# A change to a kernel

A Trainium2 kernel in raw Bass. Each change is traced through the code before it is run; then its result is given, and at the end why.

## The inputs

From the reference program:

~~~python
D_MODEL = 1024
BATCH = 1
SEQ = 2048
DEPTH = 1
HEAD_DIM = 64
ROPE_THETA = 10000.0
RMS_EPS = 1e-6
NEG_INF = -1e30
DIL_PAIRS = ((128, 1), (512, 4), (2048, 16))
DIL_HEADS = 4
DIL_TOTAL_HEADS = len(DIL_PAIRS) * DIL_HEADS
DIL_W = DIL_TOTAL_HEADS * HEAD_DIM
DIL_BLOCK = 64
SWA_Q_HEADS = 8
SWA_KV_HEADS = 2
SWA_WINDOW = 128
SWA_BLOCK = 128
SWA_QW = SWA_Q_HEADS * HEAD_DIM
SWA_KVW = SWA_KV_HEADS * HEAD_DIM
N_BRANCHES = 2
IN_SPLITS = tuple(int(v) for v in np.cumsum([DIL_W, DIL_W, DIL_W, SWA_QW, SWA_KVW, SWA_KVW, D_MODEL]))
IN_WIDTH = 3 * DIL_W + SWA_QW + 2 * SWA_KVW + N_BRANCHES * D_MODEL
MOE_GROUPS = 4
EXPERTS_PER_GROUP = 8
N_EXPERTS = MOE_GROUPS * EXPERTS_PER_GROUP
TOP_K = 2
D_EXPERT = 512
MOE_BLOCK = 128
N_MOD = 6
kernel_name = 'hybrid_dilated_swa_hmoe_adaln_encoder'
_drawn_inputs = setup_inputs
def setup_inputs(seed: int = 0) -> dict:
    key = jax.random.key(seed)
    ks = jax.random.split(key, 20)
    f32 = jnp.float32
    nrm = lambda k, shape, fan: jax.random.normal(k, shape, f32) * (fan ** -0.5)
    L, D = DEPTH, D_MODEL
    return {
        'x': jax.random.normal(ks[0], (BATCH, SEQ, D), f32),
        'c': jax.random.normal(ks[1], (BATCH, D), f32),
        'positions': jnp.broadcast_to(jnp.arange(SEQ, dtype=jnp.int32), (BATCH, SEQ)),
        'w_ada': nrm(ks[2], (L, D, N_MOD * D), D),
        'b_ada': 0.02 * jax.random.normal(ks[3], (L, N_MOD * D), f32),
        'g_mix': 1.0 + 0.05 * jax.random.normal(ks[4], (L, D), f32),
        'w_in': nrm(ks[5], (L, D, IN_WIDTH), D),
        'sink_logits': jax.random.normal(ks[6], (L, SWA_Q_HEADS), f32),
        'w_branch_a': nrm(ks[7], (L, DIL_HEADS * HEAD_DIM, D), DIL_HEADS * HEAD_DIM),
        'w_branch_b': nrm(ks[8], (L, SWA_QW, D), SWA_QW),
        'w_out': nrm(ks[9], (L, D, D), D),
        'g_ffn': 1.0 + 0.05 * jax.random.normal(ks[10], (L, D), f32),
        'w_group': nrm(ks[11], (L, D, MOE_GROUPS), D),
        'b_group': 0.01 * jax.random.normal(ks[12], (L, MOE_GROUPS), f32),
        'w_route': nrm(ks[13], (L, D, N_EXPERTS), D),
        'b_route': 0.01 * jax.random.normal(ks[14], (L, N_EXPERTS), f32),
        'w_expert_gate': nrm(ks[15], (L, N_EXPERTS, D, D_EXPERT), D),
        'w_expert_up': nrm(ks[16], (L, N_EXPERTS, D, D_EXPERT), D),
        'w_expert_down': nrm(ks[17], (L, N_EXPERTS, D_EXPERT, D), D_EXPERT),
        'g_final': 1.0 + 0.05 * jax.random.normal(ks[18], (D,), f32),
    }
def setup_inputs(seed=0):
    import zlib
    import numpy as np
    out = dict(_drawn_inputs(seed))
    spreads = {}
    factors = {'sink_logits': 8.0, 'b_group': 3.189, 'b_route': 3.824}
    for name, (base, spread) in spreads.items():
        noise = np.random.default_rng([zlib.crc32(name.encode()), seed]).standard_normal(out[name].shape)
        drawn = base * np.exp(spread * noise) if base else spread * noise
        out[name] = __import__('jax').numpy.asarray(drawn.astype(out[name].dtype))
    for name, factor in factors.items():
        out[name] = (out[name] * factor).astype(out[name].dtype)
    return out
~~~

## The kernel

This version passes the check below. Parts that the changes do not touch are left out, as marked.

~~~python
import numpy as np
import concourse.bass as bass
from concourse import mybir
from contextlib import ExitStack
F32 = mybir.dt.float32
F32R = mybir.dt.float32r
BF16 = mybir.dt.bfloat16
F16 = mybir.dt.float16
I32 = mybir.dt.int32
ALU = mybir.AluOpType
ACT = mybir.ActivationFunctionType
AX = mybir.AxisListType
ds = bass.ds
P = 128
SEQ = 2048
D = 1024
KD = D // P
TT = SEQ // P
HD = 64
HALF = HD // 2
DILATIONS = (1, 4, 16)
DIL_HEADS = 4
SWA_HEADS = 8
SCALE = HD ** -0.5
EPS = 1e-6
NEG = -1e30
THETA = 10000.0
N_MOD = 6
E = 32
GROUPS = 4
PER_GROUP = E // GROUPS
DE = 512
KE = DE // P
BLK = 128
MAX_BLOCKS = SEQ * 2 // BLK + E
CHUNK = 512
PAD_ROWS = P
ROUND = 4
ROUNDS = SEQ // P // ROUND
FIRST_MOD = 4
LAG = ROUND + 1
RING = 6
PIECES = KD + KE
assert PIECES == 2 * RING
MOD_CHUNKS = N_MOD * D // CHUNK
MOD_HALVES = 2 * FIRST_MOD
MOD_LOADS = MOD_HALVES // 4
LATE_CHUNKS = MOD_CHUNKS - FIRST_MOD
LATE = LATE_CHUNKS * KD
OUT_LOADS = KD // 4
PASSES = 8
PASS_COLS = 384
TILES_PER_GROUP = 2 * TT
PIECE = PASS_COLS // 2
SWA_T0 = 3 * TILES_PER_GROUP
STEPS = 4 * TILES_PER_GROUP
STAT = HD + 2
OUT_K = 6
GATE_COLS = KD * 2 * P + OUT_K * P
CHUNKS = SEQ // CHUNK
TILES = CHUNK // P
NJOBS = 6
def wait(eng, sem, n):
    if not (isinstance(n, int) and n <= 0):
        eng.wait_ge(sem, n)
class Chain:
    def __init__(self, eng, sem):
        self.eng, self.sem, self.n = eng, sem, 0
    def __call__(self, ins):
        ins.then_inc(self.sem, 1)
        self.n = self.n + 1
        return ins
    def join(self):
        wait(self.eng, self.sem, self.n)
def two_pi_parts():
    rest, parts = 2 * np.pi, []
    for bits in (8, 10, 24):
        scale = 2.0 ** (bits - 1 - np.floor(np.log2(rest)))
        parts.append(float(np.float32(np.floor(rest * scale) / scale)))
        rest -= parts[-1]
    return parts
# ... lines 82 to 84 left out
def body(nc, A, out, ctx):
# ... lines 86 to 108 left out
    A1 = keep("A1", [P, KD])
    B1 = keep("B1", [P, KD])
    hT = keep("hT", [P, KD, SEQ])
# ... lines 112 to 238 left out
    both = ug("both", E, BF16)
# ... lines 240 to 288 left out
    bank = [ctx.enter_context(nc.psum_tensor(f"bank{i}", [P, 512], F32)) for i in range(3)]
    S_ps = ctx.enter_context(nc.psum_tensor("S_ps", [P, 2, 512], F32))
    E_ps = ctx.enter_context(nc.psum_tensor("E_ps", [P, 2, 512], F32))
    O_ps = ctx.enter_context(nc.psum_tensor("O_ps", [P, 512], F32))
    PS = [bank[0], bank[1], bank[2], S_ps[:, 0, :], S_ps[:, 1, :], E_ps[:, 0, :], E_ps[:, 1, :], O_ps]
    sems = {}
    def sem(name):
        if name not in sems:
            sems[name] = ctx.enter_context(nc.semaphore(name))
        return sems[name]
# ... lines 299 to 374 left out
    def _(sp):
# ... lines 376 to 378 left out
        def ada_half(n):
            j, h = n // 2, n % 2
            wait(sp, sem("mod_mm"), n - 3)
            sp.dma_start(wada[n % 4][:], wv[:, h * (KD // 2):(h + 1) * (KD // 2), j * CHUNK:(j + 1) * CHUNK]).then_inc(sem(f"slot_in{n % 4}"), 16)
        def x_in_round(q):
            for r in range(2):
                wait(sp, sem(f"xn_ready{r}"), ROUND // 2 * (q - 1))
            sp.dma_start(x_round[q % 2][:], xv[:, ROUND * q:ROUND * (q + 1), :]).then_inc(sem(f"x_in{q % 2}"), 16)
        def late_in(m):
            wait(sp, sem("late_added"), m - 1)
            j, k = FIRST_MOD + m // KD, m % KD
            sp.dma_start(late_w[m % 2][:].rearrange("p (a n) -> p a n", a=1), wv[:, k:k + 1, j * CHUNK:(j + 1) * CHUNK]).then_inc(sem(f"late_in{m % 2}"), 16)
        def late_offsets_in(i):
            wait(sp, sem("late_rows"), i)
            j = FIRST_MOD + i
            sp.dma_start(late_bias[:], A["b_ada"][0:1, j * CHUNK:(j + 1) * CHUNK]).then_inc(sem("g_in"), 16)
            if j // 2 == 4:
                sp.dma_start(late_gain[:], A["g_ffn"][0:1, (j % 2) * CHUNK:(j % 2 + 1) * CHUNK]).then_inc(sem("g_in"), 16)
        def late_out(i):
            sp.wait_ge(sem("late_rows"), i + 1)
            j = FIRST_MOD + i
            sp.dma_start(rows_d[j // 2:j // 2 + 1, (j % 2) * CHUNK:(j % 2 + 1) * CHUNK], late_row[:]).then_inc(sem("rows_out"), 16)
        def piece(n, c):
            if not isinstance(n, int) or n >= TT + 2:
                sp.wait_ge(sem("w_lo_ready"), n - 1)
            t = n % TT
            sp.dma_start(w_raw[c][:].rearrange("p (a b m) -> p a b m", a=1, b=1), wq[:, ds(n // TT, 1), ds(t // 2, 1), c * PIECE:(c + 1) * PIECE]).then_inc(sem(f"w_in{c}"), 16)
        sp.dma_start(c_col[:], A["c"].rearrange("a (k p) -> p (a k)", p=P), allow_slow_non_contiguous=True).then_inc(sem("c_in"), 16)
        sp.dma_start(bias_col[:], A["b_ada"][0:1, 0:2 * D].rearrange("a (j p) -> p (a j)", p=P), allow_slow_non_contiguous=True).then_inc(sem("g_in"), 16)
        sp.dma_start(gain_col[:], A["g_mix"][0:1, :].rearrange("a (j p) -> p (a j)", p=P), allow_slow_non_contiguous=True).then_inc(sem("g_in"), 16)
        x_in_round(0)
        pos = A["positions"]
        sp.dma_start(pos_i[:, 0:TT], pos.rearrange("a (t i) -> i (a t)", i=P), allow_slow_non_contiguous=True).then_inc(sem("pos_in"), 16)
        for r in range(4):
            sp.dma_start(pos_i[:, TT + 4 * r:TT + 4 * r + 4], pos.rearrange("a (b i r) -> r i (a b)", i=P, r=4)[r], allow_slow_non_contiguous=True).then_inc(sem("pos_in"), 16)
        sp.dma_start(pos_i[:, 2 * TT:3 * TT], pos.rearrange("a (i r) -> i (a r)", i=P)).then_inc(sem("pos_in"), 16)
        sp.dma_start(sink_bc[:], A["sink_logits"][0:1, :].broadcast_to([P, SWA_HEADS])).then_inc(sem("pos_in"), 16)
        for n in range(MOD_HALVES):
            ada_half(n)
        x_in_round(1)
        for h in range(2):
            rows = slice(h * (KD // 2), (h + 1) * (KD // 2))
            sp.dma_start(w_first[:, rows, :].rearrange("p (a k) m -> p a k m", a=1), wq[:, 0:1, rows, :]).then_inc(sem(f"w_in{h}"), 16)
        for n in range(TT, TT + 2):
            piece(n, n % 2)
# ... lines 424 to 429 stand in the diff
            if late_piece(T) is not None and T + 1 < LATE:
                late_in(T + 1)
            if late_piece(T) is not None and T % KD == KD // 2:
                late_offsets_in(T // KD)
            if late_due(T, 4) is not None:
                late_out(late_due(T, 4))
            if g is not None:
                S = T - 3
                s, t = (S // TT) % 2, tile_of(S)
                tok = first_token(g, t)
                for u in units(g):
                    sp.wait_ge(sem("o_done"), unit(g, S, u) + 1)
                    if g < 3:
                        d = dilation(g)
                        dst = o_dil[g:g + 1, ds(tok, P, step=d), ds(s * (2 * STAT), 2 * STAT)]
                        src = o_row[1 - c][u][:].rearrange("p h m -> p (h m)")
                        dst = dst.rearrange("a p m -> (a p) m")
                    else:
                        dst = o_swa[ds(tok, P), ds(s * 256 + u * 128, 128)].rearrange("p (h m) -> p h m", h=2)
                        src = o_row[1 - c][u][:, :, 0:HD]
                    sp.dma_start(dst, src).then_inc(sem(f"o_out{1 - c}{u}"), 16)
            if loads and not (isinstance(T, int) and T + TT + 2 >= PASSES * TT):
                piece(T + TT + 2, c)
        schedule(sp, step)
        for c in range(2):
            sp.wait_ge(sem(f"o_out{c}0"), 16 * STEPS // 2)
            sp.wait_ge(sem(f"o_out{c}1"), 16 * TILES_PER_GROUP // 2)
        gv = A["w_gb"]
        def gate_piece(tile, j, last_use):
            wait(sp, sem("g_lo_ready"), last_use)
            cols = slice(j * (GATE_COLS // 2), (j + 1) * (GATE_COLS // 2))
            sp.dma_start(g_raw[j][:], gv[ds(tile, 1), :, cols].rearrange("a p m -> (a p) m")).then_inc(sem(f"g_in{j}"), 16)
        odv = o_dil.rearrange("g (t p) m -> p t g m", p=P)
        obv = o_swa.rearrange("(t p) m -> p t m", p=P)
        def merge_in(j):
            q, tile = j // TILES, j % TILES
            if j >= 2:
                sp.wait_ge(sem("oT_done"), max(job_of((j - 2) // TILES, (j - 2) % TILES, rows) for rows in "ab"))
# ... lines 468 to 491 left out
        for k in range(KD):
            wait(sp, sem("wo_lo_ready"), k - 3)
# ... lines 494 to 522 left out
        sp.sem_inc(sem("h2_stored"), 1)
# ... lines 524 to 569 left out
        for r in range(ROUND):
            sp.sem_inc(sem(f"out_stored{r}"), 16)
# ... lines 572 to 594 left out
    def _(pool):
# ... lines 596 to 600 left out
                                pattern=[[-1, P]], channel_multiplier=1).then_inc(sem("ident_ready"), 1)
        for k in range(HALF):
            last = nc.gpsimd.memset(invf[:, k:k + 1], float(inv_freq[k]))
        last.then_inc(sem("invf_ready"), 1)
        for m, w, var in ((mask_dil, HD, 4), (mask_swa, P, 3)):
            n = P + 2 * w
            ch(nc.gpsimd.memset(m[:], 0.0))
            ch.join()
            for v in range(var):
                cuts = [(1, -1, 0), (-1, 1, 2 * w)]
                if v in (0, 3):
                    cuts.append((1, 0, -w))
                if v in (2, 3):
                    cuts.append((-1, 0, P + w - 1))
                for step_c, step_i, b in cuts:
                    ch(nc.gpsimd.affine_select(out=m[:, v, :], in_=m[:, v, :], compare_op=ALU.is_ge, fill=NEG, base=b,
                                               pattern=[[step_c, n]], channel_multiplier=step_i))
                    ch.join()
        def tile_src(g, T):
            tok = first_token(g, tile_of(T))
            return hT[:, :, ds(tok, P, step=dilation(g))]
        def lower_tile(T, c, g):
            pool.wait_ge(sem("h_hi_ready"), T + 1)
            nc.gpsimd.tensor_tensor(h_lo[c][:], tile_src(g, T), h_hi[c][:].bitcast(F32), ALU.subtract).then_inc(sem("h_lo_ready"), 1)
        def lower_piece(n, c):
            pool.wait_ge(sem("w_hi_ready"), n + 1)
            k = weight_row(n)
            cols = slice(c * PIECE, (c + 1) * PIECE)
            raw = w_raw[c][:].rearrange("p (a m) -> p a m", a=1)
            nc.gpsimd.tensor_tensor(w_lo[:, ds(k, 1), cols], raw, w_hi[:, ds(k, 1), cols].bitcast(F32), ALU.subtract).then_inc(sem("w_lo_ready"), 1)
        def lower_first(i):
            pool.wait_ge(sem("w_hi_ready"), 4 * (i + 1))
            rows = slice(2 * i, 2 * i + 2)
            nc.gpsimd.tensor_tensor(w_lo[:, rows, :], w_first[:, rows, :], w_hi[:, rows, :].bitcast(F32), ALU.subtract).then_inc(sem("w_lo_ready"), 4)
        for t in range(1, TT, 2):
            pool.wait_ge(sem("rstd"), t // ROUND + 1)
            wait(pool, sem("xT_done"), t - 1)
            nc.gpsimd.tensor_scalar(xn[1][:], x_round[t // ROUND % 2][:, t % ROUND, :], rstd1[:, t % ROUND:t % ROUND + 1], None, ALU.mult).then_inc(sem("xn_ready1"), 1)
# ... lines 639 to 644 stand in the diff
        for t, lo, hi in ((kT_dil, 0, HD), (kT_dil, HD + SEQ, 2 * HD + SEQ), (kT_swa, 0, P), (kT_swa, P + SEQ, 2 * P + SEQ)):
            ch(nc.gpsimd.memset(t[:, lo:hi], 0.0))
        ch(nc.gpsimd.memset(v_dil[0:HD, 0, :], 0.0))
        ch.join()
        ch(nc.gpsimd.memset(v_dil[HD:P, TT, :], 0.0))
        ch.join()
        ch(nc.gpsimd.memset(v_swa[:, 0, :], 0.0))
        nc.gpsimd.memset(v_swa[:, TT + 1, :], 0.0).then_inc(sem("attn_consts"), 1)
        def step(T, c, gs, loads):
            if gs[0] is not None:
                lower_tile(T + 1, 1 - c, gs[0])
            if loads and not (isinstance(T, int) and T + TT >= PASSES * TT):
                lower_piece(T + TT, c)
        schedule(pool, step)
        def lower_gate(n, c):
                for j in range(2):
                    pool.wait_ge(sem("g_hi_ready"), 2 * n + j + 1)
                    cols = slice(j * (GATE_COLS // 2), (j + 1) * (GATE_COLS // 2))
                    nc.gpsimd.tensor_tensor(g_lo[c][:, cols], g_raw[j][:], g_hi[c][:, cols].bitcast(F32), ALU.subtract).then_inc(sem("g_lo_ready"), 1)
        with pool.Fori(0, CHUNKS * KD // 2) as i:
            for c in range(2):
                lower_gate(2 * i + c, c)
        def lower_tile_out(t, c):
            pool.wait_ge(sem("m_hi_ready"), t + 1)
            nc.gpsimd.tensor_tensor(m_lo[c][:], m_in[c][:], m_hi[c][:].bitcast(F32), ALU.subtract).then_inc(sem("m_lo_ready"), 1)
        lower_tile_out(0, 0)
        pool.wait_ge(sem("wo_hi_ready"), 2)
        nc.gpsimd.memset(zero_rows[:], 0.0).then_inc(sem("zero_rows"), 1)
        lower_tile_out(1, 1)
        with pool.Fori(1, TT // 2) as i:
            for c in range(2):
                lower_tile_out(2 * i + c, c)
        pool.wait_ge(sem("logits_ready"), TT)
        exact = dict(allow_small_or_imprecise_dtypes=True)
        ch(nc.gpsimd.iota(iota_e[:], pattern=[[0, TT], [1, E]], base=0, channel_multiplier=0, **exact))
        ch(nc.gpsimd.iota(iota_r[:], pattern=[[1, P]], base=0, channel_multiplier=0, **exact))
        ch(nc.gpsimd.iota(iota_b[:], pattern=[[1, MAX_BLOCKS]], base=0, channel_multiplier=0, **exact))
        ch(nc.gpsimd.iota(flat_id[:], pattern=[[2 * P, TT], [1, 2]], base=-SEQ, channel_multiplier=2, **exact))
        ch(nc.gpsimd.iota(pad_id[:, 0:1], pattern=[[0, 1]], base=2 * SEQ, channel_multiplier=1, **exact))
# ... lines 684 to 692 left out
        def gather_block(g):
            nc.gpsimd.tensor_copy(gi[:], gather_idx[:, ds(g, 1)]).then_inc(sem("gi_ready"), 1)
            pool.wait_ge(sem("gi_ready"), g + 1)
            pool.sem_inc(sem("row_dmas"), 1)
            nc.gpsimd.indirect_dma_start(xg[:], None, h2_d, bass.IndirectOffsetOnAxis(ap=gi[:, 0:1], axis=0)).then_inc(sem("xg_in"), 16)
        def scatter_block(g):
# ... lines 699 to 701 left out
            pool.sem_inc(sem("row_dmas"), 1)
            nc.gpsimd.indirect_dma_start(y_d, bass.IndirectOffsetOnAxis(ap=si[:, 0:1], axis=0), y_sb[:], None).then_inc(sem("y_out"), 16)
        pool.sem_inc(sem("y_free"), 1)
        gather_block(0)
        pool.wait_ge(sem("xgT_done"), 1)
        gather_block(1)
        pool.wait_ge(sem("xgT_done"), 2)
        gather_block(2)
        with pool.Fori(1, total) as g:
            pool.wait_ge(sem("xgT_done"), g + 2)
            gather_block(g + 2)
            scatter_block(g - 1)
            pool.wait_ge(sem("y_out"), 16 * g)
            pool.sem_inc(sem("y_free"), 1)
        scatter_block(total - 1)
        pool.wait_ge(sem("y_out"), 16 * total)
        pool.wait_ge(sem("xg_in"), 16 * (total + 2))
        pool.sem_inc(sem("experts_done"), 1)
    @block.scalar
    def _(act):
        act.wait_ge(sem("c_in"), 16)
        nc.scalar.activation(c_sil[:], c_col[:], ACT.Silu).then_inc(sem("c_silu"), 1)
        def raise_tile(T, c, g):
            tok = first_token(g, tile_of(T))
            nc.scalar.activation(h_hi[c][:], hT[:, :, ds(tok, P, step=dilation(g))], ACT.Copy).then_inc(sem("h_hi_ready"), 1)
        def raise_piece(T, c):
            act.wait_ge(sem(f"w_in{c}"), 16 * (T // 2 + 2))
            n = T + TT
            k = weight_row(n)
            raw = w_raw[c][:].rearrange("p (a m) -> p a m", a=1)
            nc.scalar.activation(w_hi[:, ds(k, 1), c * PIECE:(c + 1) * PIECE], raw, ACT.Copy).then_inc(sem("w_hi_ready"), 1)
        def squares(q):
            act.wait_ge(sem(f"x_in{q % 2}"), 16 * (q // 2 + 1))
            for r in range(ROUND):
                wait(act, sem("sumsq"), ROUND * q + r)
                nc.scalar.activation(sq1[:], x_round[q % 2][:, r, :], ACT.Square, accum_out=ssq1[:, r:r + 1]).then_inc(sem("sumsq"), 1)
            act.wait_ge(sem("meansq"), q + 1)
            nc.scalar.activation(rms1[:], ms1[:], ACT.Sqrt).then_inc(sem("rms"), 1)
        def scale_row(t):
            act.wait_ge(sem("rstd"), t // ROUND + 1)
            wait(act, sem("xT_done"), t - 1)
            nc.scalar.activation(xn[0][:], x_round[t // ROUND % 2][:, t % ROUND, :], ACT.Copy, scale=rstd1[:, t % ROUND:t % ROUND + 1]).then_inc(sem("xn_ready0"), 1)
        def raise_first(i):
# ... lines 745 to 750 stand in the diff
                act.wait_ge(sem("reduced"), 2)
# ... lines 752 to 761 stand in the diff
            act.wait_ge(sem("proj_done"), T + 1)
            wait(act, sem("rot_done"), T)
            t = tile_of(T)
            src = bank[c]
            nq = 256 if g < 3 else 320
            nc.scalar.activation(qk_raw[:, 0:nq], src[:, 0:nq], ACT.Copy)
            if g < 3:
                nc.scalar.activation(v_dil[HD:P, ds(t, 1), :], src[0:HD, 256:384].rearrange("p (a m) -> p a m", a=1), ACT.Copy)
                last = nc.scalar.activation(v_dil[0:HD, ds(t + 1, 1), :], src[HD:P, 256:384].rearrange("p (a m) -> p a m", a=1), ACT.Copy)
            else:
                last = nc.scalar.activation(v_swa[:, ds(t + 1, 1), :], src[:, 320:384].rearrange("p (a m) -> p a m", a=1), ACT.Copy)
            last.then_inc(sem("proj_evicted"), 1)
        def step(T, c, gs, loads):
            if gs[0] is not None:
                raise_tile(T + 1, 1 - c, gs[0])
            if loads and not (isinstance(T, int) and T + TT >= PASSES * TT):
                raise_piece(T, c)
            g2, g3 = gs[3], gs[4]
            def probs_T(u):
                n = unit(g3, T - 3, u)
                act.wait_ge(sem("eT_done"), n + 1)
                w = 256 if g3 < 3 else 384
                src = E_ps[:, 0, :] if g3 < 3 else E_ps[:, :, 0:384]
                if g3 < 3:
                    src = src.rearrange("p (h w) -> p h w", h=2)
                nc.scalar.activation(eT[:, :, 0:w], src, ACT.Copy).then_inc(sem("eT_ready"), 1)
            def exponentials(u):
                n = unit(g2, T - 2, u)
                act.wait_ge(sem("max_ready"), n + 1)
                w = 256 if g2 < 3 else 384
                row = o_row[c][u]
                for h in range(2):
                    last = nc.scalar.activation(e_sb[u][:, h, 0:w], e_sb[u][:, h, 0:w], ACT.Exp, bias=row[:, h, HD:HD + 1],
                                                scale=SCALE, accum_out=row[:, h, HD + 1:HD + 2])
                if g2 == 3:
                    last = nc.scalar.activation(esk[c][u][:], snk[c][u][:], ACT.Exp)
                last.then_inc(sem("exp_done"), 1)
            if g3 is not None:
# ... lines 800 to 814 left out
        def raise_chunk(q, k, cc):
            nc.scalar.activation(x_hi[cc][:, ds(k, 1), :], hT[:, ds(k, 1), ds(q * CHUNK, CHUNK)], ACT.Copy).then_inc(sem("x_hi_ready"), 1)
# ... lines 817 to 820 left out
        def job_out(q, m):
# ... lines 822 to 829 left out
            nc.scalar.activation(dst, PS[job_bank(q, m)][:].rearrange("p (k s) -> p k s", k=dst.shape[1]), ACT.Copy).then_inc(sem("oT_ready"), 1)
# ... lines 831 to 835 left out
        for c in range(2):
            act.sem_inc(sem(f"mT_out{c}"), 16)
# ... lines 838 to 852 left out
        for q in range(CHUNKS):
            more = q + 1 < CHUNKS
            for n in range(KD):
# ... lines 856 to 865 left out
                for j in range(2):
                    last = nc.scalar.activation(sig[:, j, :], PS[4 * c + j][:], ACT.Sigmoid)
# ... lines 868 to 876 left out
        def high_tile(t, c, i):
            act.wait_ge(sem(f"m_in{c}"), 16 * (i + 1))
            wait(act, sem("y_done"), t - 1)
# ... lines 880 to 885 left out
        def evict_tile(t):
            act.wait_ge(sem("h2T_done"), t + 1)
            for j in range(2):
                last = nc.scalar.activation(h2T[:, 4 * j:4 * j + 4, :], PS[4 + j][:].rearrange("p (k s) -> p k s", k=4), ACT.Copy)
# ... lines 890 to 915 left out
        def next_expert_high(g, e):
            wait(act, sem("gu_done"), g)
            for j in range(KD):
                gate_up_high(e + 1, j, j % RING, ring_count(e, j))
        def down_high(g, e, extra=0):
            wait(act, sem("down_done"), g)
# ... lines 922 to 925 left out
        def rows_T(g):
# ... lines 927 to 929 left out
            for j in range(2):
                last = nc.scalar.activation(x_hiT[:, 4 * j:4 * j + 4, :], PS[2 + j][:].rearrange("p (k s) -> p k s", k=4), ACT.Copy)
            last.then_inc(sem("xT_high"), 1)
        def rows_out(g):
            act.wait_ge(sem("down_done"), g + 1)
            act.wait_ge(sem("y_free"), g + 1)
            for j in range(2):
                last = nc.scalar.activation(y_sb[:, j * 512:(j + 1) * 512], PS[4 + j][:], ACT.Copy)
            last.then_inc(sem("y_ready"), 1)
        def block(g):
            act.wait_ge(sem("gu_done"), g + 1)
            wait(act, sem("hT_done"), g)
            nc.scalar.activation(hg[:], PS[0][:], ACT.Silu).then_inc(sem("silu_done"), 1)
# ... lines 943 to 946 left out
            nc.scalar.activation(h_hiT[:], PS[6][:].rearrange("p (k s) -> p k s", k=KE), ACT.Copy).then_inc(sem("hT_high"), 1)
# ... lines 948 to 950 left out
        act.sem_inc(sem("y_ready"), 1)
# ... lines 952 to 968 left out
                    down_high(g, e, 16)
        rows_out(total - 1)
        def weigh(q, r):
            t = ROUND * q + r
            act.wait_ge(sem(f"slot_in{r}"), 16 * (MOD_LOADS + OUT_LOADS) + 32 * (q + 1))
            wait(act, sem(f"out_stored{r}"), 16 * q)
            act.sem_inc(sem("last_waits"), 1)
            w0 = pair_w[:, ds(t, 1), 0:1].rearrange("p a b -> p (a b)")
            nc.scalar.activation(acc_row(t), yp[r][:, 0, :], ACT.Copy, scale=w0).then_inc(sem("first_weighed"), 1)
        def roots(q):
            act.wait_ge(sem("meansq"), ROUNDS + TT + q + 1)
            nc.scalar.activation(rms3[:], ms3[:], ACT.Sqrt).then_inc(sem("rms"), 1)
        def last_round(q, more):
            for r in range(ROUND):
                if r < ROUND - 1:
                    weigh(q, r + 1)
                elif more:
                    weigh(q + 1, 0)
                if r == 0 and not (isinstance(q, int) and q == 0):
                    roots(q - 1)
                t = ROUND * q + r
                wait(act, sem("sumsq"), 2 * TT + t)
                act.wait_ge(sem("acc_ready"), t + 1)
                act.sem_inc(sem("last_waits"), 1)
                nc.scalar.activation(sq3[:], acc_row(t), ACT.Square, accum_out=ssq3[:, r:r + 1]).then_inc(sem("sumsq"), 1)
        weigh(0, 0)
        last_round(0, True)
        with act.Fori(1, TT // ROUND - 1) as q:
            last_round(q, True)
        last_round(TT // ROUND - 1, False)
        roots(TT // ROUND - 1)
    @block.vector
    def _(dve):
        ch = Chain(dve, sem("dve_chain"))
        link = lambda ins: (ch(ins), ch.join())
        def take_columns():
            dve.wait_ge(sem("mod_mm"), MOD_HALVES)
            dve.wait_ge(sem("g_in"), 32)
# ... lines 1007 to 1012 stand in the diff
            dve.wait_ge(sem("rms"), q + 1)
            for r in range(2):
                wait(dve, sem(f"xn_ready{r}"), ROUND // 2 * q)
# ... lines 1016 to 1022 stand in the diff
        dve.wait_ge(sem("pos_in"), 112)
        dve.wait_ge(sem("invf_ready"), 1)
        link(nc.vector.tensor_copy(pos_f[:], pos_i[:]))
        pf = pos_f[:].rearrange("p (t a) -> p t a", a=1).broadcast_to([P, 3 * TT, HALF])
        fr = invf[:].rearrange("p (a f) -> p a f", a=1).broadcast_to([P, 3 * TT, HALF])
        link(nc.vector.tensor_tensor(ang[:], pf, fr, ALU.mult))
        link(nc.vector.tensor_scalar(turn[:], ang[:], float(1 / (2 * np.pi)), MAGIC, ALU.mult, ALU.add))
        row_stats(0)
        link(nc.vector.tensor_scalar(turn[:], turn[:], -MAGIC, None, ALU.add))
        for part in PI2:
            link(nc.vector.scalar_tensor_tensor(ang[:], turn[:], -part, ang[:], ALU.mult, ALU.add))
        lim = 3.1415925
        nc.vector.tensor_scalar(ang[:], ang[:], lim, -lim, ALU.min, ALU.max).then_inc(sem("reduced"), 1)
        dve.wait_ge(sem("reduced"), 1)
        link(nc.vector.scalar_tensor_tensor(turn[:], ang[:], -1.0, ang[:], ALU.mult, ALU.max))
        nc.vector.tensor_scalar(turn[:], turn[:], -1.0, float(np.pi / 2), ALU.mult, ALU.add).then_inc(sem("reduced"), 1)
        link(nc.vector.tensor_scalar(nsink[:], sink_bc[:], -1.0, None, ALU.mult))
        row_stats(1)
        take_columns()
        for t in range(TT):
            take_tile(t)
            if t % ROUND == ROUND - 1 and t // ROUND + 2 < ROUNDS:
                row_stats(t // ROUND + 2)
        dve.wait_ge(sem("attn_consts"), 1)
        dve.wait_ge(sem("angles_ready"), 2)
        def rotary(S, g):
            row = tile_of(S) + (0 if g == 3 else TT * g)
            nh = 4 if g < 3 else 5
            dve.wait_ge(sem("proj_evicted"), S + 1)
            wait(dve, sem("qkT_done"), S)
            cos_b = cos_t[:, ds(row, 1), :].broadcast_to([P, 2 * nh, HALF])
            sin_b = sin_t[:, ds(row, 1), :].broadcast_to([P, nh, HALF])
            raw = qk_raw[:, 0:nh * HD]
            r4 = raw.rearrange("p (h m) -> p h m", h=nh)
            tmp4 = qk_tmp[:, 0:nh * HD].rearrange("p (h m) -> p h m", h=nh)
            nc.vector.tensor_tensor(qk_rot[:, 0:nh * HD].rearrange("p (h m) -> p h m", m=HALF), raw.rearrange("p (h m) -> p h m", m=HALF), cos_b, ALU.mult)
            nc.vector.scalar_tensor_tensor(tmp4[:, :, 0:HALF], r4[:, :, HALF:HD], -1.0, sin_b, ALU.mult, ALU.mult)
            nc.vector.tensor_tensor(tmp4[:, :, HALF:HD], r4[:, :, 0:HALF], sin_b, ALU.mult).then_inc(sem("rot_parts"), 1)
            dve.wait_ge(sem("rot_parts"), S + 1)
            nc.vector.tensor_tensor(qk_rot[:, 0:nh * HD], qk_rot[:, 0:nh * HD], qk_tmp[:, 0:nh * HD], ALU.add).then_inc(sem("rot_done"), 1)
        def late_add(m):
            i, k = m // KD, m % KD
            dve.wait_ge(sem(f"late_in{m % 2}"), 16 * (m // 2 + 1))
            wait(dve, sem("late_added"), m)
            acc, w, by = late_sum[i % 2][:], late_w[m % 2][:], c_sil[:, k:k + 1]
            if k == 0:
                wait(dve, sem("late_mm"), i - 1)
# ... lines 1070 to 1073 left out
        def late_take(i):
# ... lines 1075 to 1077 left out
            wait(dve, sem("rows_out"), 16 * i)
            ins = nc.vector.tensor_tensor(late_row[:], PS[4][0:1, :], late_bias[:], ALU.add)
# ... lines 1080 to 1083 left out
        def step(T, c, gs, loads):
# ... lines 1085 to 1102 left out
            for u in (0, 1):
                if g2 is not None and u in units(g2):
# ... lines 1105 to 1109 left out
                    if g2 < 3:
                        src = S_ps[:, 0, :].rearrange("p (h w) -> p h w", h=2)
                        mk = mask_dil
                    else:
                        src, mk = S_ps[:, :, 0:384], mask_swa
                    m = mk[:, ds(mask_index(g2, tile_of(S)), 1), :].broadcast_to([P, 2, w])
                    nc.vector.tensor_tensor(e, src, m, ALU.add).then_inc(sem("masked"), 1)
# ... lines 1117 to 1119 left out
                    wait(dve, sem("max_ready"), n)
                    nc.vector.tensor_reduce(mx[:], e, AX.X, ALU.max).then_inc(sem("maxed"), 1)
                    dve.wait_ge(sem("maxed"), n + 1)
                    wait(dve, sem(f"o_out{c}{u}"), 8 * (S - c) if u == 0 else 8 * (S - c) - 8 * SWA_T0)
# ... lines 1124 to 1131 left out
                if g3 is not None and u in units(g3):
# ... lines 1133 to 1136 left out
                    src = O_ps[:, 0:P].rearrange("p (h m) -> p h m", h=2)
                    if g3 < 3:
                        nc.vector.tensor_copy(row[:, :, 0:HD], src).then_inc(sem("o_done"), 1)
                    else:
# ... lines 1141 to 1146 left out
                        nc.vector.tensor_tensor(row[:, :, 0:HD], src, rb, ALU.mult).then_inc(sem("o_done"), 1)
# ... lines 1148 to 1154 left out
        def lower_chunk(q, k, cc):
            dve.wait_ge(sem("x_hi_ready"), KD * q + k + 1)
            at = (slice(None), ds(k, 1), ds(q * CHUNK, CHUNK))
            nc.vector.tensor_tensor(hT_lo[at], hT[at], x_hi[cc][:, ds(k, 1), :].bitcast(F32), ALU.subtract).then_inc(sem("x_lo_ready"), 1)
# ... lines 1159 to 1188 left out
        dve.sem_inc(sem("gated"), 2)
# ... lines 1190 to 1194 left out
        for q in range(CHUNKS):
            more = q + 1 < CHUNKS
            for n in range(KD):
# ... lines 1198 to 1204 left out
                nc.vector.tensor_tensor(sig[:, 0, :], sig[:, 0, :], PS[4 * c + 2][:], ALU.mult)
                nc.vector.tensor_tensor(sig[:, 1, :], sig[:, 1, :], PS[4 * c + 3][:], ALU.mult).then_inc(sem("gated"), 1)
# ... lines 1207 to 1214 left out
        def residual(t, c, i):
            dve.wait_ge(sem("y_done"), t + 1)
            wait(dve, sem(f"x1_out{c}"), 32 * i)
            for j in range(2):
                last = nc.vector.tensor_tensor(x1[c][:, j * 512:(j + 1) * 512], PS[2 * c + j][:], gt1b[:, j * 512:(j + 1) * 512], ALU.mult)
# ... lines 1220 to 1231 left out
        def take_logits(t):
            dve.wait_ge(sem("logits_done"), t + 1)
            nc.vector.tensor_copy(logits[:, ds(t, 1), :], PS[6][:, 0:GROUPS + E].rearrange("p (a n) -> p a n", a=1)).then_inc(sem("logits_ready"), 1)
# ... lines 1235 to 1276 left out
        link(nc.vector.tensor_scalar(cnt_i[:], PS[1][:, 0:E], float(BLK - 1), None, ALU.add))
# ... lines 1278 to 1292 left out
        rk = PS[0][:, 0:TT * E].rearrange("p (t e) -> p t e", e=E)
# ... lines 1294 to 1311 left out
        link(nc.vector.tensor_copy(tab[:], PS[2][:, 0:2 * MAX_BLOCKS].rearrange("p (a b) -> p a b", a=2)))
# ... lines 1313 to 1318 left out
        dve.sem_inc(sem("tables_ready"), 1)
# ... lines 1320 to 1330 left out
        def rows_low(g):
            dve.wait_ge(sem("xT_high"), g + 1)
            for j in range(2):
                last = nc.vector.tensor_tensor(x_loT[:, 4 * j:4 * j + 4, :], PS[2 + j][:].rearrange("p (k s) -> p k s", k=4), x_hiT[:, 4 * j:4 * j + 4, :].bitcast(F32), ALU.subtract)
            last.then_inc(sem("xT_ready"), 1)
        def block(g):
            dve.wait_ge(sem("silu_done"), g + 1)
            nc.vector.tensor_tensor(hg[:], hg[:], PS[1][:], ALU.mult).then_inc(sem("h_ready"), 1)
            rows_low(g + 1)
            dve.wait_ge(sem("hT_high"), g + 1)
            nc.vector.tensor_tensor(h_loT[:], PS[6][:].rearrange("p (k s) -> p k s", k=KE), h_hiT[:].bitcast(F32), ALU.subtract).then_inc(sem("hT_ready"), 1)
# ... lines 1342 to 1378 left out
            dve.wait_ge(sem("rstd"), ROUNDS + TT + q + 1)
        def finish(t, r):
            nc.vector.scalar_tensor_tensor(acc_row(t), acc_row(t), rstd3[:, r:r + 1], gfb[:], ALU.mult, ALU.mult).then_inc(sem("out_ready"), 1)
        def last_round(q):
            for r in range(ROUND):
                t = ROUND * q + r
                total_row(q, r)
                if not isinstance(q, int) or t >= ROUND:
                    if r == 0:
                        if not isinstance(q, int) or q > 1:
                            finish(t - LAG, ROUND - 1)
                        means(q - 1)
                    else:
                        if r == 1:
                            inverse_roots(q - 1)
                        finish(t - LAG, r - 1)
        last_round(0)
        last_round(1)
        with dve.Fori(2, TT // ROUND) as q:
            last_round(q)
        finish(TT - LAG, ROUND - 1)
        means(TT // ROUND - 1)
        inverse_roots(TT // ROUND - 1)
        for r in range(ROUND):
            finish(TT - ROUND + r, r)
    @block.tensor
    def _(pe):
        pe.wait_ge(sem("ident_ready"), 1)
        pe.wait_ge(sem("c_silu"), 1)
        def mod_chunk(j):
            for h in range(2):
                n = 2 * j + h
                pe.wait_ge(sem(f"slot_in{n % 4}"), 16 * (n // 4 + 1))
            for c in range(CHUNK // P):
                col = bank[2][:, 4 * j + c:4 * j + c + 1]
                for k in range(KD):
                    w = wada[(2 * j + k // (KD // 2)) % 4][:, k % (KD // 2), c * P:(c + 1) * P]
                    last = nc.tensor.matmul(col, w, c_sil[:, k:k + 1], start=(k == 0), stop=(k == KD - 1))
            last.then_inc(sem("mod_mm"), 2)
# ... lines 1418 to 1423 stand in the diff
        for j in range(FIRST_MOD):
            mod_chunk(j)
            if j == 1:
                turn_first(0)
                turn_first(1)
# ... lines 1429 to 1434 stand in the diff
                for a, (x, w) in enumerate(((h_hi, w_hi), (h_hi, w_lo), (h_lo, w_hi))):
                    last = nc.tensor.matmul(bank[c][:, 0:PASS_COLS].rearrange("p (a m) -> p a m", a=1), x[c][:, k, :], w[:, ds(row + k, 1), :], start=(k == 0 and a == 0), stop=(k == KD - 1 and a == 2))
            if ks[-1] == KD - 1:
                last.then_inc(sem("proj_done"), 1)
        def step(T, c, gs, loads):
            g, g1, g2, g3 = gs[1], gs[2], gs[3], gs[4]
            if g is not None:
                pe.wait_ge(sem("h_lo_ready"), T + 1)
                pe.wait_ge(sem("w_lo_ready"), TT * (T // TT) + TT)
                wait(pe, sem("proj_evicted"), T - 1)
                project(T, c, g, (0, 1, 2, 3))
            if late_due(T, 2) is not None:
                i = late_due(T, 2)
                pe.wait_ge(sem("late_added"), KD * (i + 1))
                wait(pe, sem("late_rows"), i)
                nc.tensor.matmul(PS[4][0:1, :], ones_col[:], late_sum[i % 2][:], start=True, stop=True).then_inc(sem("late_mm"), 1)
            if g1 is not None:
                pe.wait_ge(sem("rot_done"), T)
                tb = bank[2]
                if g1 < 3:
                    nc.tensor.transpose(tb[:, 0:P], qk_rot[:, 0:P], ident[:])
                    last = nc.tensor.transpose(tb[:, P:2 * P], qk_rot[:, P:2 * P], ident[:])
                else:
                    nc.tensor.transpose(tb[:, 0:P], qk_rot[:, 0:P], ident[:])
                    nc.tensor.transpose(tb[:, P:2 * P], qk_rot[:, P:2 * P], ident[:])
                    last = nc.tensor.transpose(tb[0:HD, 2 * P:3 * P], qk_rot[:, 2 * P:2 * P + HD], ident[:])
                last.then_inc(sem("qkT_done"), 1)
            if g is not None:
                project(T, c, g, (4, 5))
            two = (g2 == 3 or g3 == 3)
            for u in (0, 1):
                if g3 is not None and u in units(g3):
                    n = unit(g3, T - 3, u)
                    pe.wait_ge(sem("exp_done"), n + 1)
                    for h in range(2):
                        for j in range(2 if g3 < 3 else 3):
                            dst = E_ps[:, 0, (2 * h + j) * P:(2 * h + j + 1) * P] if g3 < 3 else E_ps[:, h, j * P:(j + 1) * P]
                            last = nc.tensor.transpose(dst, e_sb[u][:, h, j * P:(j + 1) * P], ident[:])
                    last.then_inc(sem("eT_done"), 1)
                if g2 is not None and u in units(g2):
# ... lines 1475 to 1480 left out
                    wait(pe, sem("masked"), n)
# ... lines 1482 to 1493 left out
                if g3 is not None and u in units(g3):
# ... lines 1495 to 1497 left out
                    wait(pe, sem("o_done"), n)
# ... lines 1499 to 1507 left out
        pe.sem_inc(sem("gates_done"), 2)
        parts = lambda w, x: ((w[0], x[0]), (w[0], x[1]), (w[1], x[0]))
        def job(q, m):
            for i, (tile, rows, k) in enumerate(JOBS[m]):
# ... lines 1512 to 1516 left out
                src = oa[j % 2] if rows == "a" else ob[j % 2]
                last = nc.tensor.transpose(PS[job_bank(q, m)][:, i * P:(i + 1) * P], src[:, k * P:(k + 1) * P], ident[:])
            last.then_inc(sem("oT_done"), 1)
        def gates(q, n):
            N, c = KD * q + n, n % 2
            xs = (x_hi[q % 2], hT_lo[:, :, q * CHUNK:(q + 1) * CHUNK])
            for j in range(2):
                for k in range(KD):
# ... lines 1525 to 1529 left out
                    for a, (w, x) in enumerate(parts((g_hi[c], g_lo[c]), xs)):
                        nc.tensor.matmul(PS[4 * c + j][:].rearrange("p (a n) -> p a n", a=1), w[:, col:col + P], x[:, k:k + 1, :],
                                         start=(k == 0 and a == 0), stop=(k == KD - 1 and a == 2))
        def branches(q, n):
            c = n % 2
            for k in range(OUT_K):
# ... lines 1536 to 1538 left out
                for a, (w, x) in enumerate(parts((g_hi[c], g_lo[c]), (o_hi, o_lo))):
                    last = nc.tensor.matmul(PS[4 * c + 2 + (k >= 2)][:].rearrange("p (a n) -> p a n", a=1), w[:, col:col + P], x[:, k:k + 1, :],
# ... lines 1541 to 1563 left out
        def out_tile(t, c, halves):
            for j in halves:
                for k in range(KD):
                    if isinstance(t, int) and t == 0 and j == 0:
                        pe.wait_ge(sem("wo_lo_ready"), k + 1)
                    for a, (x, w) in enumerate(((m_hi, wo_hi), (m_hi, wo_lo), (m_lo, wo_hi))):
                        last = nc.tensor.matmul(PS[2 * c + j][:], x[c][:, k, :], w[:, k, j * 512:(j + 1) * 512],
# ... lines 1571 to 1573 left out
        def turn_tile(t, c):
            pe.wait_ge(sem("h2_ready"), t + 1)
            wait(pe, sem("h2T_ready"), t)
            for k in range(KD):
                last = nc.tensor.transpose(PS[4 + k // 4][:, (k % 4) * P:(k % 4 + 1) * P], h2[c][:, k * P:(k + 1) * P], ident[:])
            last.then_inc(sem("h2T_done"), 1)
        def route_tile(t):
            pe.wait_ge(sem("h2T_ready"), t + 1)
            wait(pe, sem("logits_ready"), t)
            for k in range(KD):
                last = nc.tensor.matmul(PS[6][:, 0:GROUPS + E], h2T[:, k, :], w_rt[:, k, :], start=(k == 0), stop=(k == KD - 1))
# ... lines 1585 to 1605 left out
        nc.tensor.matmul(PS[0][:, 0:TT * E], tri[:], M, start=True, stop=False)
        for back in range(1, TT):
            nc.tensor.matmul(PS[0][:, back * E:TT * E], all_ones[:], M[:, 0:(TT - back) * E], start=False, stop=(back == TT - 1))
        for t in range(TT):
            last = nc.tensor.matmul(PS[1][:, 0:E], all_ones[:], M[:, t * E:(t + 1) * E], start=(t == 0), stop=(t == TT - 1))
        last.then_inc(sem("ranks_done"), 1)
        for k in range(2):
            pe.wait_ge(sem("oh_ready"), k + 1)
            for t in range(TT):
                last = nc.tensor.matmul(PS[2][:, 0:2 * MAX_BLOCKS], lane_oh[k][:, t, :], blk_oh[k][:, t].rearrange("p a b -> p (a b)"),
# ... lines 1616 to 1619 left out
        def turn_rows(g):
            pe.wait_ge(sem("xg_in"), 16 * (g + 1))
            wait(pe, sem("xT_ready"), g)
            for k in range(KD):
                last = nc.tensor.transpose(PS[2 + k // 4][:, (k % 4) * P:(k % 4 + 1) * P], xg[:, k * P:(k + 1) * P], ident[:])
            last.then_inc(sem("xgT_done"), 1)
        def gate_up(g, e):
            pe.wait_ge(sem("xT_ready"), g + 1)
            pe.wait_ge(sem("gu_lo_ready"), KD * (e + 1))
            wait(pe, sem("h_ready"), g)
            for k in range(KD):
                for j in range(2):
                    for a, (x, part) in enumerate(((x_hiT, 0), (x_hiT, 1), (x_loT, 0))):
                        last = nc.tensor.matmul(PS[j][:].rearrange("p (a n) -> p a n", a=1), x[:, k, :], gu[:, ds(gu_row(e, part, k), 1), j * DE:(j + 1) * DE],
                                                start=(k == 0 and a == 0), stop=(k == KD - 1 and a == 2))
            last.then_inc(sem("gu_done"), 1)
        def down(g, e):
# ... lines 1637 to 1639 left out
            for k in range(KE):
                for j in range(2):
                    for a, (x, w) in enumerate(((h_hiT, dn_hi), (h_hiT, dn_lo), (h_loT, dn_hi))):
                        last = nc.tensor.matmul(PS[4 + j][:], x[:, k, :], w[:, k, j * 512:(j + 1) * 512],
                                                start=(k == 0 and a == 0), stop=(k == KE - 1 and a == 2))
            last.then_inc(sem("down_done"), 1)
        def turn_hidden(g):
            pe.wait_ge(sem("h_ready"), g + 1)
            for k in range(KE):
                last = nc.tensor.transpose(PS[6][:, k * P:(k + 1) * P], hg[:, k * P:(k + 1) * P], ident[:])
# ... lines 1650 to 1669 left out
def kernel(**inputs):
# ... lines 1671 to 1679 left out
    def columns(*runs):
        return _np.concatenate([w[:, at:at + n] for at, n in runs], axis=1)
    passes = [columns((q0 + p * P, P), (k0 + p * P, P), (v0 + p * P, P)) for p in range(6)]
    passes += [columns((qb + p * 4 * HD, 4 * HD), (kb + p * HD, HD), (vb + p * HD, HD)) for p in range(2)]
# ... lines 1684 to 1702 left out
~~~

## The check

Each version is built for the chip and then run in the instruction-level simulator with its race detector on. The run must end, and the outputs must be finite and agree with the reference within bounds. A version can fail by a data race, a semaphore race, a deadlock, NaN or inf, wrong values, a read of memory that it has not written, or a refusal by the build. The simulator fills memory that was never written with NaN and refuses most reads of bytes that still belong to an earlier tile.

## Change 1, to the kernel above

~~~diff
--- before.py
+++ after.py
@@ -424,6 +424,7 @@
         x_in_round(2)
         x_in_round(3)
         sp.wait_ge(sem("h_all"), TT)
+        sp.wait_ge(sem("h_all_act"), TT // 2)
         late_in(0)
         def step(T, c, gs, loads):
             g = gs[4]
@@ -639,6 +640,7 @@
             if t >= TT // 2:
                 lower_first((t - TT // 2) // 2)
         pool.wait_ge(sem("h_all"), TT)
+        pool.wait_ge(sem("h_all_act"), TT // 2)
         lower_tile(0, 0, 0)
         for q in qst:
             ch(nc.gpsimd.memset(q[:], 0.0))
@@ -745,6 +747,13 @@
             act.wait_ge(sem(f"w_in{i // 2}"), 16)
             rows = slice(2 * i, 2 * i + 2)
             nc.scalar.activation(w_hi[:, rows, :], w_first[:, rows, :], ACT.Copy).then_inc(sem("w_hi_ready"), 4)
+        def take_tile(t):
+            act.wait_ge(sem("columns"), 1)
+            act.wait_ge(sem("xT_done"), t + 1)
+            for k in range(KD // 2, KD):
+                src = PS[3 + 2 * (t % 2) + k // 4][:, (k % 4) * P:(k % 4 + 1) * P]
+                last = nc.scalar.activation(hT[:, k, t * P:(t + 1) * P], src, ACT.Identity, bias=B1[:, k:k + 1], scale=A1[:, k:k + 1])
+            last.then_inc(sem("h_all_act"), 1)
         for q in range(ROUNDS):
             squares(q)
             if q == 1:
@@ -752,10 +761,15 @@
                 nc.scalar.activation(sin_t[:], ang[:], ACT.Sin).then_inc(sem("angles_ready"), 1)
                 nc.scalar.activation(cos_t[:], turn[:], ACT.Sin).then_inc(sem("angles_ready"), 1)
             for r in range(0, ROUND, 2):
+                if q > 0:
+                    take_tile(ROUND * (q - 1) + r + 1)
                 scale_row(ROUND * q + r)
                 if q >= 2:
                     raise_first(2 * (q - 2) + r // 2)
+        for t in range(TT - ROUND + 1, TT, 2):
+            take_tile(t)
         act.wait_ge(sem("h_all"), TT)
+        act.wait_ge(sem("h_all_act"), TT // 2)
         raise_tile(0, 0, 0)
         act.wait_ge(sem("attn_consts"), 1)
         def take_projection(T, c, g):
@@ -1007,6 +1021,7 @@
             link(nc.vector.tensor_tensor(B1[:], bank[2][:, 0:KD], bias_col[:, 0:KD], ALU.add))
             link(nc.vector.tensor_tensor(A1[:], bank[2][:, KD:2 * KD], bias_col[:, KD:2 * KD], ALU.add))
             link(nc.vector.scalar_tensor_tensor(A1[:], A1[:], 1.0, gain_col[:], ALU.add, ALU.mult))
+            dve.sem_inc(sem("columns"), 1)
         def row_stats(q):
             dve.wait_ge(sem("sumsq"), ROUND * (q + 1))
             nc.vector.tensor_scalar(ms1[:], ssq1[:], 1.0 / D, EPS, ALU.mult, ALU.add).then_inc(sem("meansq"), 1)
@@ -1016,7 +1031,7 @@
             nc.vector.reciprocal(rstd1[:], rms1[:]).then_inc(sem("rstd"), 1)
         def take_tile(t):
             dve.wait_ge(sem("xT_done"), t + 1)
-            for k in range(KD):
+            for k in range(KD // (t % 2 + 1)):
                 src = PS[3 + 2 * (t % 2) + k // 4][:, (k % 4) * P:(k % 4 + 1) * P]
                 last = nc.vector.tensor_scalar(hT[:, k, t * P:(t + 1) * P], src, A1[:, k:k + 1], B1[:, k:k + 1], ALU.mult, ALU.add)
             last.then_inc(sem("h_all"), 1)
@@ -1418,6 +1433,8 @@
         def turn_first(t):
             pe.wait_ge(sem(f"xn_ready{t % 2}"), t // 2 + 1)
             wait(pe, sem("h_all"), t - 1)
+            if t % 2 == 1:
+                wait(pe, sem("h_all_act"), t // 2)
             for k in range(KD):
                 last = nc.tensor.transpose(PS[3 + 2 * (t % 2) + k // 4][:, (k % 4) * P:(k % 4 + 1) * P], xn[t % 2][:, k * P:(k + 1) * P], ident[:])
             last.then_inc(sem("xT_done"), 1)
@@ -1429,6 +1446,7 @@
         for t in range(2, TT):
             turn_first(t)
         pe.wait_ge(sem("h_all"), TT)
+        pe.wait_ge(sem("h_all_act"), TT // 2)
         def project(T, c, g, ks):
             row = ((T // TT) % 2) * KD
             for k in ks:
~~~

### Trace

1. The hunks in order.
- SP: a wait `h_all_act >= 8` before `late_in(0)`.
- Pool: the same wait before `lower_tile(0, 0, 0)`.
- ACT: a new `take_tile(t)` handles k = 4..7, reads PS and A1/B1, writes hT and increments `h_all_act`.
- ACT loop: it is called inside the rounds for q > 0, then for the tail tiles, and a final wait is added.
- DVE `take_columns`: `sem_inc(columns)` is added.
- DVE `take_tile`: the range becomes `KD // (t % 2 + 1)`.
- PE `turn_first`: odd t waits `h_all_act >= t // 2`; one more wait precedes the projections.

2. Is every piece of hT written exactly once? For even t, DVE runs range(8), so k = 0..7. For odd t it runs range(4), so k = 0..3, and ACT does `range(KD // 2, KD)` = 4..7. ACT's tiles are `ROUND * (q - 1) + r + 1`: q=1 gives 1, 3; q=2 gives 5, 7; q=3 gives 9, 11. The tail `range(13, 16, 2)` gives 13, 15. That is eight odd tiles, so `h_all_act` ends at 8 = TT // 2, and every final wait can be met. DVE still increments `h_all` once per tile, 16 in all. Coverage is complete.

3. Can ACT and DVE collide in a PSUM bank? For odd t the index is `3 + 2 + k // 4`: DVE reads PS[5] (E_ps half 0) and ACT reads PS[6] (E_ps half 1). The Trainium skill's PSUM page says different banks may be accessed together. DVE on an even tile uses PS[3] and PS[4], which ACT does not touch here. PE writing tile t+1 uses the other pair. No bank is shared between the readers.

4. Can PE overwrite a bank ACT still reads? `turn_first(3)` rewrites PS[5..6] of tile 1. It waits `h_all >= 2` (DVE tiles 0, 1) and `h_all_act >= 1` (ACT tile 1). `turn_first(9)` waits `h_all_act >= 4`, meaning tiles 1, 3, 5, 7. `turn_first(15)` waits 7, meaning tiles up to 13. For t=1, t // 2 = 0 and `wait` skips it, since the banks have no earlier reader. Even t needs no ACT count because only DVE reads PS[3..4], and `h_all >= t - 1` covers t-2. Each reuse is ordered.

5. Are A1 and B1 ready for ACT? `take_columns` writes B1, A1, then A1 again, each through `link`, which increments `dve_chain` and joins. The sequencer-only `dve.sem_inc(sem("columns"), 1)` comes after the final join, so the last write has completed rather than merely been dispatched. ACT waits `columns >= 1` before reading. In the printed lines nothing else increments `columns` or rewrites these tiles.

6. Does ACT read finished transposes? `xT_done >= t + 1` with increments by PE alone, attached to each tile's last transpose; the skill's PSUM page gives in-order completion for TensorE. The `h_all_act` increment rides on the fourth activation of the FIFO ScalarE.

7. Does the new ACT order deadlock? Start: squares(0), scale_row(0), scale_row(2), squares(1), the Sin pair, then take_tile(1). DVE row_stats(1) needs `xn_ready0 >= 2` and `xn_ready1 >= 2`. scale_row(2) needs `xT_done >= 1` and Pool's t=3 needs 2; `turn_first(0)` and `turn_first(1)` do not wait for `h_all_act` and follow mod chunk 1. DVE then takes columns after PE's chunks 2 and 3, whose loads precede `x_in_round(1)` on SP. take_tile(1) proceeds, then scale_row(4) (rstd 2, xT_done 3).
take_tile(3) needs `turn_first(3)`, which needs take_tile(1) on ACT, already issued earlier, and DVE tiles 0, 1. scale_row(6) needs `xT_done >= 5`: `turn_first(4)` needs scale_row(4) and `h_all >= 3`. No cycle.

8. A middle trip, q=2. squares(2) waits `meansq >= 3` from DVE row_stats(2), which follows DVE tile 3. Row_stats(2) also waits `xn_ready1 >= 4`, Pool's t=7, needing `xT_done >= 6`. `turn_first(5)` needs `h_all >= 4` (tile 3 on DVE) and `h_all_act >= 2` (take_tile(3), earlier on ACT). Satisfied before row_stats(2) returns. take_tile(5) then finds xT_done 6. scale_row(8) needs xT_done 7: `turn_first(6)` needs DVE tile 4, after row_stats(2). take_tile(7) needs `turn_first(7)`: `h_all_act >= 3`, take_tile(5), issued before.

9. Last round. row_stats(3) needs `xn_ready1 >= 6`, Pool t=11, with `xT_done >= 10`. `turn_first(9)` needs `h_all >= 8` and `h_all_act >= 4`, take_tile(7), done. Pool passed lower_first(0) at t=9 with w_hi_ready 4 from raise_first(0), which ACT issued in round 2. Then take_tile(9), scale_row(12), raise_first(2), take_tile(11), scale_row(14), raise_first(3). Pool's lower_first(1) at t=11 needs 8, already there. take_tile(13) needs `turn_first(13)`: `xn_ready1 >= 7`, Pool t=13, plus `h_all_act >= 6`, tiles up to 11. take_tile(15) needs 7. Pool's t=15 needs xT_done 14, supplied by `turn_first(13)`. The schedule ends.

10. Do later readers of hT wait for ACT's part? ACT's raise_tile, Pool, PE and SP each wait both counts. DVE has no direct wait, but before going on it waits `attn_consts`, which Pool increments only after its own `h_all_act` wait. So DVE's later hT reads are ordered too.

11. Is the activation legal and right? It computes Identity(scale*in + bias) = A1*x + B1 with [P,1] FP32 operands, PSUM source, SBUF destination. The skill's ScalarE page allows per-partition scale and bias pointers, and lists identity among cheap filler functions. A single fused rounding against DVE's two steps changes only last bits. Two more semaphores are used; the total cannot be formed from the printed lines.

12. The riskiest access is PE rewriting PS[6] while ACT reads an odd tile; `wait(pe, sem("h_all_act"), t // 2)` closes it. The interleaving on ACT runs through to tile 15 without a cycle. The forecast is that the version passes, with small residual doubt over omitted lines.

Verdict before the run: it passes the check (chance of passing: 92 in 100).

### Result

The version passed the check. It also gave the right result on a Trainium2 chip.

## Why change 1 passed

A near version failed with a data race:

~~~text
PsumBankConflict: PSUM bank conflict (core 0): DVE READ(S_ps) and the earlier Activation READ(S_ps) both use PSUM bank 4, partitions 0-31, and nothing orders them: the earlier instruction is Activation instruction #17 and engine DVE is only synchronized with Activation instructions through #13.
Prior Instruction I-2416 : ACT Activation out=[dt.float32@sb_hT_54_set+14336:[[16384, 128], [1, 128]]] in=[dt.float32@S_ps_set+896:[[1024, 128], [1, 128]], dt.float32@sb_B1_53_set+7:[[8, 128], [1, 1]], dt.float32@sb_A1_52_set+7:[[8, 128], [1, 1]], 0] func=ActivationFunctionType.Identity  update:S[h_all_act]++1
[cut]
~~~

From that version to this one (the hunks that bear on the fault; 4 others are left out):

~~~diff
--- before.py
+++ after.py
@@ -39,5 +39,4 @@
 ROUNDS = SEQ // P // ROUND
 FIRST_MOD = 4
-DVE_K = KD - 2
 LAG = ROUND + 1
 RING = 6
@@ -752,5 +751,5 @@
             act.wait_ge(sem("columns"), 1)
             act.wait_ge(sem("xT_done"), t + 1)
-            for k in range(DVE_K, KD):
+            for k in range(KD // 2, KD):
                 src = PS[3 + 2 * (t % 2) + k // 4][:, (k % 4) * P:(k % 4 + 1) * P]
                 last = nc.scalar.activation(hT[:, k, t * P:(t + 1) * P], src, ACT.Identity, bias=B1[:, k:k + 1], scale=A1[:, k:k + 1])
@@ -764,13 +763,12 @@
             for r in range(0, ROUND, 2):
                 if q > 0:
-                    for t in range(ROUND * (q - 1) + r, ROUND * (q - 1) + r + 2):
-                        take_tile(t)
+                    take_tile(ROUND * (q - 1) + r + 1)
                 scale_row(ROUND * q + r)
                 if q >= 2:
                     raise_first(2 * (q - 2) + r // 2)
-        for t in range(TT - ROUND, TT):
+        for t in range(TT - ROUND + 1, TT, 2):
             take_tile(t)
         act.wait_ge(sem("h_all"), TT)
-        act.wait_ge(sem("h_all_act"), TT)
+        act.wait_ge(sem("h_all_act"), TT // 2)
         raise_tile(0, 0, 0)
         act.wait_ge(sem("attn_consts"), 1)
@@ -1034,5 +1032,5 @@
         def take_tile(t):
             dve.wait_ge(sem("xT_done"), t + 1)
-            for k in range(DVE_K):
+            for k in range(KD // (t % 2 + 1)):
                 src = PS[3 + 2 * (t % 2) + k // 4][:, (k % 4) * P:(k % 4 + 1) * P]
                 last = nc.vector.tensor_scalar(hT[:, k, t * P:(t + 1) * P], src, A1[:, k:k + 1], B1[:, k:k + 1], ALU.mult, ALU.add)
~~~

The riskiest place is two engines reading one transposed tile out of PSUM. The deciding rule is in both the message and the Trainium skill's PSUM page: two engines on one bank and quadrant must be ordered, reads included.

The near version ran `range(DVE_K)` on DVE and `range(DVE_K, KD)` on ACT, with `DVE_K = KD - 2`. ACT took k = 6, 7 while DVE took k = 4, 5 from the same bank. The message fits: `hT_54_set+14336` is 7 × 2048, so k = 7, t = 0; `S_ps_set+896` is 512 + 384, the last quarter of `S_ps[:, 1, :]`, which is `PS[4]`. The partner is not named beyond DVE; likely it is tile 0's k = 4 or 5 read. For that tile DVE waited only for `xT_done`, and ACT for `columns` and `xT_done`; neither semaphore orders the two engines' reads of the tile against each other.

Here ACT takes `range(KD // 2, KD)` of odd tiles, always `PS[6]`. DVE's `range(KD // (t % 2 + 1))` stops at k = 3 there, `PS[5]`, and its even tiles use `PS[3]` and `PS[4]`. The two readers share no bank. PE reuse of `PS[6]` is held by `wait(pe, sem("h_all_act"), t // 2)`, and A1/B1 by `columns` after the joined chain.

The trace in hindsight. Step 3 decided it: it separates ACT's `PS[6]` from DVE's `PS[3]`, `PS[4]` and `PS[5]`, exactly the point on which the near version failed. Step 4 closes PE's reuse: tile 3 needs count 1, tile 9 needs 4, tile 15 needs 7. 

Recounted: eight ACT tiles, 1 to 15 odd; Pool's t=11 needs `xT_done` 10 and t=15 needs 14; `turn_first(13)` needs `h_all_act` 6. All agree with the code.

Step 11 left the semaphore total open and step 12 the omitted lines; the accepted build and the passing run settle both for the simulator, and the chip run gave the right result.

To carry over. When evacuation of a transposed or matmul tile is split between VectorE and ScalarE, turn the split index into a PSUM bank for each tile parity and check that no bank has two unordered readers; disjoint columns of one bank are not enough.
